# A change to a kernel

A Trainium2 kernel in raw Bass. Each change is traced through the code before it is run; then its result is given, and at the end why.

## The inputs

From the reference program:

~~~python
D_MODEL = 1024
BATCH = 1
SEQ = 256
DEPTH = 1
RET_HEADS = 4
RET_QK_DIM = 128
RET_V_DIM = 256
RET_CHUNK = 128
RET_QK_W = RET_HEADS * RET_QK_DIM
RET_V_W = RET_HEADS * RET_V_DIM
NA_HEADS = 8
NA_HEAD_DIM = 64
NA_W = NA_HEADS * NA_HEAD_DIM
GRID_W = 64
NA_WIN_ROWS = 8
NA_WIN_COLS = 16
NA_Q_BLOCK_COLS = 16
NA_K_BLOCK_COLS = 32
NA_REL_ROWS = 2 * NA_WIN_ROWS - 1
NA_REL_COLS = 2 * NA_WIN_COLS - 1
D_FF = 2816
RMS_EPS = 1e-6
ROPE_BASE = 10000.0
NEG_INF = -1e30
MIX_SPLITS = (RET_QK_W, RET_QK_W, RET_V_W, RET_V_W, NA_W, NA_W, NA_W, D_MODEL, D_MODEL)
MIX_IN_W = sum(MIX_SPLITS)
DEPTH_2 = 2
N_MIXERS = 2
N_A = (DEPTH_2 + 1) // 2
N_B = DEPTH_2 // 2
WIDTH = 3 * D_MODEL // 2
LRU_HEADS = 12
LRU_BLOCK = WIDTH // LRU_HEADS
CONV_A = 4
CONV_B = 3
LRU_C = 8.0
NORM_EPS = 1e-6
_drawn_inputs = setup_inputs
def setup_inputs(seed=0):
    out = dict(first_inputs(seed))
    for name, value in second_inputs(seed + 1).items():
        if name != "x":
            out[name + "_2"] = value
    return out
def setup_inputs(seed=0):
    import zlib
    import numpy as np
    out = dict(_drawn_inputs(seed))
    spreads = {}
    factors = {'na_rel_bias': 8.0,
     'ffn2_post_norm': 3.031,
     'norm_g_2': 3.491,
     'a_conv_b_2': 3.123,
     'a_gate_b_2': 8.0,
     'final_g_2': 2.836}
    for name, (base, spread) in spreads.items():
        noise = np.random.default_rng([zlib.crc32(name.encode()), seed]).standard_normal(out[name].shape)
        drawn = base * np.exp(spread * noise) if base else spread * noise
        out[name] = __import__('jax').numpy.asarray(drawn.astype(out[name].dtype))
    for name, factor in factors.items():
        out[name] = (out[name] * factor).astype(out[name].dtype)
    return out
~~~

## The kernel

This version passes the check below. Parts that the changes do not touch are left out, as marked.

~~~python
from contextlib import ExitStack
import numpy as np
import concourse.bass as bass
from concourse import mybir
F32 = mybir.dt.float32
F32R = mybir.dt.float32r
ALU = mybir.AluOpType
ACT = mybir.ActivationFunctionType
P = 128
S = 256
T = S // P
DM = 1024
KD = DM // P
FF = 2816
W2 = 1536
CH = W2 // P
RH, RQ, RV = 4, 128, 256
# ... lines 18 to 22 left out
BIG = 1e30
UNIT = 512
GROUP = 4 * UNIT
RING = 4
STAGES = [("f1_in", 22), ("f1_out", 11), ("mix_in", 26), ("na_out", 2), ("ret_out", 4), ("mix_out", 4),
          ("f2_in", 22), ("f2_out", 11), ("a_in", 12), ("a_out", 6), ("b_in", 24), ("b_out", 6)]
# ... lines 29 to 51 stand in the diff
                RELEASE.append(("acc", FIRST_ACC[_name] + (_g // 2 if _name.endswith("_in") else 0) + 1))
        else:
            RELEASE.append(("used", 1 + sum(kind == "used" for kind, _ in RELEASE)))
NORMS = [(0, False, 0.0, None), (1, True, 0.5, "f1_out"), (2, True, 1.0, "mix_out"), (3, True, 0.5, "f2_out"),
         (4, False, 1.0, "a_out"), (5, False, 1.0, "b_out")]
NEXT_GROUP = [FIRST_GROUP[name] for name in ("f1_in", "mix_in", "f2_in", "a_in", "b_in")] + [NG]
class Chain:
    def __init__(self, engine, semaphore):
        self.engine, self.semaphore, self.base, self.n = engine, semaphore, 0, 0
# ... lines 61 to 64 left out
def build(nc, weights, x_in, gains, ident_in, rot_in, colmask_in, dist_in, decay_in, lam_in, bias_in, gate_w_in,
          gate_b_in, conv_a_in, conv_ab_in, conv_b_in, out):
    with ExitStack() as ctx:
        base = nc.sbuf_base + (-nc.sbuf_base) % 32
        cursor = [base]
        def at(name, shape, dt, offset):
            return nc.alloc_sbuf_tensor_at(name, shape, dt, offset=offset)
# ... lines 72 to 77 left out
        def sem(name):
            return ctx.enter_context(nc.semaphore(name))
        raw = sb("raw", [P, RING, GROUP])
        w_hi = sb("w_hi", [P, RING, GROUP], F32R)
        w_lo = sb("w_lo", [P, RING, GROUP], F32R)
        xT_hi = sb("xT_hi", [P, KD, S], F32R)
        xT_lo = sb("xT_lo", [P, KD, S], F32R)
# ... lines 85 to 110 left out
        area = cursor[0]
        temp_at = nc.sbuf_usable_end - 4 * T * DM - 64
        temp_at = temp_at() if callable(temp_at) else temp_at
        temp_at -= temp_at % 32
        assert temp_at - area >= 67584, temp_at - area
        tmp = at("tmp", [P, T, DM], F32, temp_at)
        hT_hi = at("hT_hi", [P, FF // P, S], F32R, area)
# ... lines 118 to 123 stand in the diff
        yretT_hi = at("yretT_hi", [P, KD, S], F32R, area)
        yretT_lo = at("yretT_lo", [P, KD, S], F32R, area + 8192)
        rqT = at("rqT", [P, RH, S], F32, area + 16384)
        rkT = at("rkT", [P, RH, S], F32, area + 20480)
        m_ret = at("m_ret", [P, T, DM], F32, area + 16384)
        rv = at("rv", [P, T, RH * RV], F32, area + 24576)
        ynaT_hi = at("ynaT_hi", [P, NH // 2, S], F32R, area + 24576)
        ynaT_lo = at("ynaT_lo", [P, NH // 2, S], F32R, area + 28672)
# ... lines 132 to 156 left out
        acc = ctx.enter_context(nc.psum_tensor("acc", [P, T, 2, UNIT], F32))
        aux = ctx.enter_context(nc.psum_tensor("aux", [P, 4, UNIT], F32))
        landed = [sem(f"landed{i}") for i in range(RING)]
        half_landed, half_hi, half_lo = sem("half_landed"), sem("half_hi"), sem("half_lo")
        hi_done = sem("hi_done")
        lo_done = sem("lo_done")
        group_used = sem("group_used")
        acc_full = [sem(f"acc_full{t}") for t in range(T)]
# ... lines 165 to 170 stand in the diff
        consts_in = sem("consts_in")
        x_landed = [sem(f"x_landed{t}") for t in range(T)]
        ident_landed = sem("ident_landed")
        gain0_landed = sem("gain0_landed")
        gains_in = sem("gains_in")
# ... lines 176 to 203 left out
        ret_acc_full = sem("ret_acc_full")
# ... lines 205 to 217 left out
        def wait_acc_free(pe, t, n):
            a = ACC_ORDER[:n].count("A")
            v = n - a
            if a:
                pe.wait_ge(acc_free_act[t], a)
            if v:
# ... lines 224 to 229 stand in the diff
            sp.dma_start(x[:, 0, :], x_in[0:P, :]).then_inc(x_landed[0], 16)
            sp.dma_start(gain_pre[:], gains[0:1, :].partition_broadcast(P)).then_inc(gain0_landed, 16)
            for g in range(RING):
                if g == 0:
                    sp.dma_start(raw[:, 0, 0:GROUP // 2], weights[0][:, 0:GROUP // 2]).then_inc(half_landed, 16)
                    sp.dma_start(raw[:, 0, GROUP // 2:], weights[0][:, GROUP // 2:]).then_inc(landed[0], 16)
# ... lines 236 to 239 left out
            with sp.Fori(1, NG // RING) as lap:
                for s in range(RING):
                    sp.wait_ge(lo_done, lap * RING + (s + 1 - RING))
                    sp.dma_start(raw[:, s, :], weights[bass.ds(lap * RING + s, 1)].rearrange("a p n -> p (a n)"))\
                        .then_inc(landed[s], 16)
            for g in range(NG // RING * RING, NG):
                sp.wait_ge(lo_done, g + 1 - RING)
                sp.dma_start(raw[:, g % RING, :], weights[g]).then_inc(landed[g % RING], 16)
# ... lines 248 to 254 left out
        def _(pool):
# ... lines 256 to 264 left out
            for dst, src in ((colmask, colmask_in), (conv_a, conv_a_in), (conv_ab, conv_ab_in),
                             (conv_b, conv_b_in), (gate_b, gate_b_in), (rot, rot_in)):
                pool.dma_start(dst[:], src).then_inc(consts_in, 16)
# ... lines 268 to 283 left out
            pool.wait_ge(bank_full, FIRST_FILL["t1"] + 4)
# ... lines 285 to 301 left out
            for n in range(2 * T):
                t = n % T
                pool.wait_ge(acc_free_dve[t], ACC_ORDER[:FIRST_ACC["mix_in"] + 4 + n // T].count("V"))
# ... lines 305 to 319 left out
            def squares(m):
# ... lines 321 to 324 left out
                g.tensor_tensor(a_square[:], four, four, ALU.mult).then_inc(squares_ready, 1)
# ... lines 326 to 332 left out
            pool.wait_ge(lo_done, late)
            g.tensor_tensor(w_lo[:, late % RING], raw[:, late % RING], w_hi[:, late % RING].bitcast(F32), ALU.subtract)\
                .then_inc(lo_done, 1)
# ... lines 336 to 338 left out
        def _(act):
            a = nc.scalar
            step = Chain(act, act_step)
            split = [0]
            def round_group(g, slot=None, wait_used=True):
                slot = g % RING if slot is None else slot
                lap = g // RING if isinstance(g, int) else None
# ... lines 346 to 352 stand in the diff
                    round_group(split[0])
                    split[0] += 1
            def round_in_loop(base_group, i, i0, b, per=4):
                slot = (base_group + b) % RING
# ... lines 357 to 363 stand in the diff
                a.activation(dst, source if source is not None else aux[:, bank], ACT.Copy, scale=scale)\
                    .then_inc(bank_hi, 1)
            def norm(n, post, factor, stage_name):
                def root(t, which):
                    c = which * 2 + t
                    step(a.activation(tmp[:, t], acc[:, t] if which == 0 else x[:, t], ACT.Square,
                                      accum_out=sumsq[:, c:c + 1]))
                    a.activation(std[:, c:c + 1], sumsq[:, c:c + 1], ACT.Sqrt, bias=eps1[:], scale=1.0 / DM)\
                        .then_inc(post_std if which == 0 else pre_std, 1)
                def first(t):
                    if post:
                        act.wait_ge(acc_full[t], FIRST_ACC[stage_name] + 1)
                        root(t, 0)
                def second(t):
                    if post:
                        act.wait_ge(x_ready, 2 * (n - 1) + t + 1)
                    elif n:
                        act.wait_ge(acc_free_dve[t], ACC_ORDER[:FIRST_ACC[stage_name] + 1].count("V"))
# ... lines 382 to 391 left out
                if n == 0:
# ... lines 393 to 395 left out
                    a.activation(w_hi[:, 0, 0:GROUP // 2], raw[:, 0, 0:GROUP // 2], ACT.Copy).then_inc(half_hi, 1)
                    act.wait_ge(landed[0], 16)
                    a.activation(w_hi[:, 0, GROUP // 2:], raw[:, 0, GROUP // 2:], ACT.Copy).then_inc(hi_done, 1)
# ... lines 399 to 424 left out
            def swiglu(which, normed):
                st = f"{which}_in"
                g0, c0, f0 = FIRST_GROUP[st], FIRST_ACC[st], FIRST_FILL[st]
                prods0 = ACC_ORDER[:c0].count("V")
                def silu(j, par, t):
                    act.wait_ge(acc_full[t], c0 + 1 + j)
                    if not (isinstance(j, int) and j == 0 and prods0 == 0):
                        act.wait_ge(acc_free_dve[t], prods0 + j)
                    a.activation(silu_g[:, t], acc[:, t, par, 0:256], ACT.Silu).then_inc(gate_ready[t], 1)
                def hidden_hi(j, par):
# ... lines 435 to 446 stand in the diff
                    silu(0, 0, 1)
                    silu(1, 1, 0)
                else:
                    silu(0, 0, 0)
                    silu(1, 1, 0)
                    round_to(g0 + 5)
                    silu(0, 0, 1)
# ... lines 454 to 473 stand in the diff
                    act.wait_ge(pT_full, s - 1)
                a.activation(prob[:, s % 2], neg_s[:, s % 2], ACT.Exp, bias=neg_max[:, s:s + 1], scale=-1.0,
                             accum_out=prob_sum[:, s:s + 1]).then_inc(p_ready, 1)
            def ret_squares(h):
                act.wait_ge(bank_full, FIRST_FILL["rp"] + h + 1)
# ... lines 479 to 486 left out
            for c in range(13):
                for t in range(T):
# ... lines 489 to 492 left out
                    act.wait_ge(acc_full[t], c0 + c + 1)
                    if c < 2:
                        if c:
                            act.wait_ge(bank_full, FIRST_FILL["nq"] + t + 1)
# ... lines 497 to 502 left out
                    elif c in (7, 8):
                        i = a.activation(y_ret[:, t, (c - 7) * 512:(c - 6) * 512], source, ACT.Tanh, scale=0.5)
                        i.then_inc(gate_ready[t], 1)
                    elif c >= 9:
                        dst, col = (m_ret, c - 9) if c < 11 else (m_na, c - 11)
# ... lines 508 to 540 left out
            g0, c0, f0 = FIRST_GROUP["a_in"], FIRST_ACC["a_in"], FIRST_FILL["a_in"]
            def conv_start(f):
                act.wait_ge(bank_full, f0 + f + 1)
# ... lines 544 to 567 left out
            def stage_columns(c, t):
                act.wait_ge(acc_full[t], c0 + c + 1)
                if c:
                    act.wait_ge(bank_full, f0 + 2 * c)
                if c < 3:
                    act_frees(t, a.activation(a_stage[:, t], acc[:, t, c % 2], ACT.Copy))
                else:
                    a.activation(a_stage[:, t], acc[:, t, c % 2], ACT.Tanh, scale=0.5).then_inc(gate_ready[t], 1)
            def each(do, *numbers):
# ... lines 577 to 628 left out
            g0, c0, f0 = FIRST_GROUP["b_in"], FIRST_ACC["b_in"], FIRST_FILL["b_in"]
# ... lines 630 to 635 left out
            def b_hi(j, par):
                act.wait_ge(b_y_ready, 1 + j)
                dst = yT_hi[:, j, :] if isinstance(j, int) else yT_hi[:, bass.ds(j, 1), :].rearrange("p a q -> p (a q)")
# ... lines 639 to 662 left out
        def _(dve):
            v = nc.vector
            step = Chain(dve, dve_step)
            split = [0]
            def low_group(g, slot):
                dve.wait_ge(hi_done, g + 1)
                v.tensor_tensor(w_lo[:, slot], raw[:, slot], w_hi[:, slot].bitcast(F32), ALU.subtract)\
                    .then_inc(lo_done, 1)
            def low_to(n):
                while split[0] < min(n, NG):
                    low_group(split[0], split[0] % RING)
                    split[0] += 1
            def low_half(g, half):
# ... lines 676 to 683 left out
                if half:
                    i.then_inc(lo_done, 1)
# ... lines 686 to 688 left out
            def low_in_loop(base_group, i, i0, b, per=4):
                low_group(i * per + (base_group + b - i0 * per), (base_group + b) % RING)
            def take_lo(stage_name, q, dst, hi, source, scale=None):
# ... lines 692 to 696 left out
                i.then_inc(bank_free, 1)
            def norm(n, post, factor, stage_name):
                posts = {1: 0, 2: 1, 3: 2}
                after = NEXT_GROUP[n]
                for t in range(T):
                    if n:
                        if t == 0:
                            dve.wait_ge(gains_in, (32, 64, 96, 112, 128)[n - 1])
                        if post:
# ... lines 706 to 709 left out
                            i.then_inc(acc_free_dve[t], 1)
                            dve.wait_ge(acc_free_dve[t], ACC_ORDER[:FIRST_ACC[stage_name] + 1].count("V"))
                            v.scalar_tensor_tensor(x[:, t], tmp[:, t], factor, x[:, t], ALU.mult, ALU.add)\
                                .then_inc(x_ready, 1)
                        else:
                            dve.wait_ge(acc_full[t], FIRST_ACC[stage_name] + 1)
                            v.tensor_tensor(x[:, t], acc[:, t].rearrange("p h n -> p (h n)"), x[:, t], ALU.add)\
                                .then_inc(acc_free_dve[t], 1)
# ... lines 718 to 727 left out
                    for h in range(2):
                        part = slice(h * 512, (h + 1) * 512)
                        v.scalar_tensor_tensor(tmp[:, t, part], x[:, t, part], rstd[:, 2 + t:3 + t],
                                               gain_pre[:, part], ALU.mult, ALU.mult).then_inc(xn_ready, 1)
# ... lines 732 to 767 left out
            def swiglu(which):
                st = f"{which}_in"
                g0, f0, q0 = FIRST_GROUP[st], FIRST_FILL[st], FIRST_SPLIT[st]
                gate0 = {"f1": 0, "f2": GATES_F2}[which]
                def up(j, par, t):
                    dve.wait_ge(gate_ready[t], gate0 + 1 + j)
                    if not (isinstance(j, int) and j < 2):
                        dve.wait_ge(bank_full, f0 - 1 + j)
                    v.tensor_tensor(prod[:, par, t], acc[:, t, par, 256:512], silu_g[:, t], ALU.mult)\
                        .then_inc(acc_free_dve[t], 1)
                def hidden_lo(j, par):
                    chunks = slice(2 * j, 2 * j + 2) if isinstance(j, int) else bass.ds(2 * j, 2)
# ... lines 780 to 791 stand in the diff
                    up(0, 0, 1)
                    up(1, 1, 0)
                else:
                    up(0, 0, 0)
                    up(1, 1, 0)
                    low_to(g0 + 5)
                    up(0, 0, 1)
# ... lines 799 to 813 stand in the diff
            def copy_fill(name, n, copies):
                dve.wait_ge(bank_full, FIRST_FILL[name] + n + 1)
                for k, (dst, src) in enumerate(copies):
                    i = v.tensor_copy(dst, src)
                i.then_inc(bank_free, 1)
            def heads_of(bank):
                return aux[:, bank].rearrange("p (c q) -> p c q", c=4)
            def rotate(t, par, n):
                source = acc[:, t, par].rearrange("p (h s i) -> p h s i", h=RH, s=2)
                turned = rot_b[:, t].rearrange("p (h s i) -> p h s i", h=RH, s=2)
# ... lines 824 to 829 left out
                i.then_inc(acc_free_dve[t], 1)
            for c in range(13):
                for t in range(T):
# ... lines 833 to 849 left out
                    if slot == 5:
                        for tt in range(T):
                            copy_fill("nk", tt, [(nkT[:, :, tt * P:(tt + 1) * P], heads_of(tt))])
                    low_to(g0 + 2 * c + 4 + t)
                    if c in (3, 4):
                        dve.wait_ge(acc_full[t], c0 + c + 1)
                        if c == 3:
                            dve.wait_ge(bank_full, FIRST_FILL["nk"] + t + 1)
                        else:
# ... lines 859 to 865 stand in the diff
                        if c == 8 and t == 1:
                            for tt in range(T):
                                dve.wait_ge(acc_free_dve[tt], ACC_ORDER[:c0 + c + 1].count("V"))
                    if 8 <= slot < 12:
                        name, dst = ("rq", rqT) if slot < 10 else ("rk", rkT)
                        copy_fill(name, t, [(dst[:, :, t * P:(t + 1) * P], heads_of(0))])
                    if 12 <= slot < 16:
                        h = slot - 12
                        dve.wait_ge(bank_full, FIRST_FILL["rs"] + h + 1)
# ... lines 875 to 877 left out
                        v.scalar_tensor_tensor(flat, aux[:, 0], RQ ** -0.5, flat, ALU.mult, ALU.mult)\
                            .then_inc(bank_free, 1)
# ... lines 880 to 886 left out
                    if 0 <= s - 2 < 16:
# ... lines 888 to 892 left out
                        v.tensor_scalar(y_na[:, n // NH, h * ND:(h + 1) * ND], aux[:, 3, 0:ND],
                                        prob_rec[:, n:n + 1], None, ALU.mult).then_inc(o_taken, 1)
# ... lines 895 to 903 left out
                    if 18 <= slot < 22:
# ... lines 905 to 909 left out
                        i.then_inc(bank_free, 1)
                        if h == RH - 1:
                            dve.wait_ge(bank_free, FIRST_FILL["rp"] + RH)
# ... lines 913 to 924 left out
                    if slot in (24, 25):
                        tt = slot - 24
                        cols = slice(tt * P, (tt + 1) * P)
                        for h in range(2):
                            chunks = slice(4 * h, 4 * h + 4)
# ... lines 930 to 932 left out
            for t in range(T):
                dve.wait_ge(acc_full[t], FIRST_ACC["na_out"] + 1)
                dve.wait_ge(acc_free_act[t], ACC_ORDER[:FIRST_ACC["na_out"]].count("A"))
                v.scalar_tensor_tensor(m_na[:, t], m_na[:, t], 1.0, acc[:, t].rearrange("p h n -> p (h n)"),
                                       ALU.add, ALU.mult).then_inc(acc_free_dve[t], 1)
            for t in range(T):
                dve.wait_ge(acc_free_dve[t], ACC_ORDER[:FIRST_ACC["na_out"] + 1].count("V"))
                if t == 1:
                    low_to(FIRST_GROUP["mix_out"] + 2)
                dve.wait_ge(ret_acc_full, t + 1)
# ... lines 943 to 948 left out
                if t == 0:
                    low_to(FIRST_GROUP["mix_out"] + 1)
                else:
                    low_to(FIRST_GROUP["mix_out"] + 4)
                for h in range(2):
                    cols, chunks = slice(t * P, (t + 1) * P), slice(4 * h, 4 * h + 4)
                    take_lo("merged", 2 * t + h, xT_lo[:, chunks, cols], xT_hi[:, chunks, cols], heads_of(2 * t + h),
                            scale=0.5)
            norm(*NORMS[2])
# ... lines 958 to 964 stand in the diff
                    for k in range(2):
                        ch = 2 * f + k
                        i = v.scalar_tensor_tensor(u[:, ch, lag:], aux[:, f % 2, k * S:(k + 1) * S - lag],
                                                   conv_a[:, ch, 3 - lag:4 - lag], u[:, ch, lag:], ALU.mult, ALU.add)
                        if k == 1 and lag < 3:
                            step(i)
                i.then_inc(bank_free, 1)
            def rates(m):
                dve.wait_ge(squares_ready, m + 1)
                v.scalar_tensor_tensor(ri[:, 4 * m:4 * m + 4, 0], a_square[:], 1.0, ri[:, 4 * m:4 * m + 4, 0],
                                       ALU.add, ALU.mult).then_inc(v_ready, 1)
# ... lines 976 to 985 left out
            def gated(n):
                dve.wait_ge(bank_full, f0 + 6 + n + 1)
                if n >= 2:
                    dve.wait_ge(bank_free, f0 + 6 + n - 1)
# ... lines 990 to 997 left out
            def branch_gate(c, t):
                dve.wait_ge(gate_ready[t], gate0 + c - 2)
                v.scalar_tensor_tensor(a_stage[:, t], a_stage[:, t], 1.0, acc[:, t, c % 2], ALU.add, ALU.mult)\
                    .then_inc(acc_free_dve[t], 1)
# ... lines 1002 to 1036 left out
            gated(5)
            gated_lo(4)
            split[0] += 1
            dve.wait_ge(lo_done, split[0])
            gated_lo(5)
            low_to(FIRST_GROUP["a_out"] + 6)
# ... lines 1043 to 1049 stand in the diff
                    dve.wait_ge(bank_full, f0 - 1 + j)
                v.tensor_tensor(b_prod[:, par, t], acc[:, t, par, 0:2 * P], b_gate[:, t], ALU.mult)\
                    .then_inc(acc_free_dve[t], 1)
            def tap(j, k):
                if isinstance(j, int):
                    return conv_b[:, j, k:k + 1]
                return conv_b[:, bass.ds(j, 1), k:k + 1].rearrange("p a b -> p (a b)")
            def b_short_conv(j, par):
                dve.wait_ge(bank_full, f0 + 1 + j)
# ... lines 1059 to 1064 left out
                v.tensor_tensor(b_y[:, par], aux[:, par, 0:S], b_conv[:], ALU.mult).then_inc(b_y_ready, 1)
            def b_lo(j, par):
                dve.wait_ge(bank_hi, q0 + 1 + j)
                one = (slice(j, j + 1) if isinstance(j, int) else bass.ds(j, 1))
                v.tensor_tensor(yT_lo[:, one, :].rearrange("p a q -> p (a q)"), b_y[:, par],
                                yT_hi[:, one, :].rearrange("p a q -> p (a q)").bitcast(F32), ALU.subtract)\
                    .then_inc(bank_free, 1)
# ... lines 1072 to 1102 left out
        def _(pe):
# ... lines 1104 to 1110 left out
            def column_tile(g, slot0, par, t, before_half=None):
                for half in range(2):
                    if before_half:
                        before_half(half)
                    by_halves = isinstance(g, int) and g == 0 and t == 0 and half == 0
                    if by_halves:
                        pe.wait_ge(half_lo, 1)
                    elif t == 0:
                        pe.wait_ge(lo_done, g + (half + 1))
                    for unit in range(4):
                        if by_halves and unit == 2:
                            pe.wait_ge(lo_done, 1)
                        i = product(acc[:, t, par], xT_hi, xT_lo, 4 * half + unit, t, (slot0 + half) % RING, unit,
                                    half == 0 and unit == 0, half == 1 and unit == 3)
                    if t == 1 and half == 0:
                        i.then_inc(group_used, 1)
                i.then_inc(acc_full[t], 1)
            def wait_operand(fills):
                pe.wait_ge(bank_free, fills)
            def out_tile(st, n, t, hi, lo, chunks, target, done, between=None):
                g = FIRST_GROUP[st] + n
                if t == 0:
                    pe.wait_ge(lo_done, g + 1)
# ... lines 1134 to 1141 left out
                elif t == 1:
                    i.then_inc(group_used, 1)
            def acc_target(t, half):
                return acc[:, t, half]
            def norm_transposes(n):
                def run(t):
                    for h in range(2):
                        pe.wait_ge(xn_ready, 4 * n + 2 * t + h + 1)
                        if FIRST_FILL[f"t{n}"]:
                            pe.wait_ge(bank_free, FIRST_FILL[f"t{n}"])
                        for c in range(4):
                            i = m.transpose(aux[:, 2 * t + h, c * P:(c + 1) * P],
                                            tmp[:, t, (4 * h + c) * P:(4 * h + c + 1) * P], ident[:])
# ... lines 1155 to 1167 stand in the diff
                            end = norm if t == 1 and n == groups - 1 else None
                            out_tile(st, n, t, hi, lo, chunks, acc_target, lambda t: (acc_full[t], 1),
                                     (lambda: norm_transposes(norm)(0)) if end else None)
                    if block[0] == 0:
                        after_first()
            def first_columns(n, st):
                run = norm_transposes(n)
                g0 = FIRST_GROUP[st]
                def operand(t):
                    return lambda half: wait_operand(FIRST_FILL[f"t{n}"] + 2 * t + half + 1)
                if n == 0:
                    run(0)
                wait_acc_free(pe, 0, FIRST_ACC[st])
# ... lines 1181 to 1191 left out
                wait_acc_free(pe, 1, FIRST_ACC[st])
                column_tile(g0, g0 % RING, 0, 1, operand(1))
                column_tile(g0 + 2, (g0 + 2) % RING, 1, 1)
            def swiglu(which, n):
                st = f"{which}_in"
                g0, c0, f0 = FIRST_GROUP[st], FIRST_ACC[st], FIRST_FILL[st]
                prods0 = ACC_ORDER[:c0].count("V")
                n_act = ACC_ORDER[:c0].count("A")
                n_dve = c0 - n_act
                def hidden_transposes(j, par):
                    for t in range(T):
                        pe.wait_ge(acc_free_dve[t], prods0 + 1 + j)
                    pe.wait_ge(bank_free, f0 if isinstance(j, int) and j < 2 else f0 - 1 + j)
                    for c in range(2):
                        for t in range(T):
# ... lines 1207 to 1228 stand in the diff
            def transposes(bank, source, n_free):
                pe.wait_ge(bank_free, n_free)
                for c in range(4):
                    i = m.transpose(aux[:, bank, c * P:(c + 1) * P], source[:, c * P:(c + 1) * P], ident[:])
                i.then_inc(bank_full, 1)
            def scores(s):
# ... lines 1235 to 1237 left out
                else:
                    pe.wait_ge(bank_free, FIRST_FILL["nk"] + 2)
# ... lines 1240 to 1257 left out
            def extras(slot):
# ... lines 1259 to 1271 left out
                if 12 <= slot < 16:
                    h = slot - 12
                    pe.wait_ge(bank_free, FIRST_FILL["rs"] + h)
# ... lines 1275 to 1278 left out
                if 18 <= slot < 22:
                    h = slot - 18
                    pe.wait_ge(bank_free, FIRST_FILL["rp"] + h)
# ... lines 1282 to 1313 left out
            for t in range(T):
                wait_acc_free(pe, t, FIRST_ACC["na_out"])
                if t == 0:
                    pe.wait_ge(bank_free, FIRST_FILL["yna"] + 2)
                for n in range(2):
                    out_tile("na_out", n, t, ynaT_hi, ynaT_lo, NH // 2, acc_target, lambda t: (acc_full[t], 1))
# ... lines 1320 to 1329 left out
            pe.wait_ge(bank_free, FIRST_FILL["yret"] + 4)
# ... lines 1331 to 1335 left out
            for t in range(T):
                wait_acc_free(pe, t, FIRST_ACC["mix_out"])
                for n in range(4):
                    pe.wait_ge(bank_free, FIRST_FILL["merged"] + 2 * t + n // 2 + 1)
                    out_tile("mix_out", n, t, xT_hi, xT_lo, KD, acc_target, lambda t: (acc_full[t], 1),
                             (lambda: norm_transposes(2)(0)) if t == 1 and n == 3 else None)
# ... lines 1342 to 1344 left out
            g0, c0, f0 = FIRST_GROUP["a_in"], FIRST_ACC["a_in"], FIRST_FILL["a_in"]
            def pair_transposes(c, banks):
                for k in range(2):
                    f = 2 * c + k
                    pe.wait_ge(bank_free, f0 + max(0, f - 1) if f < 8 else f0 + 6 if f < 10 else f0 + f - 3)
# ... lines 1350 to 1355 left out
            def lru_gates(ch):
                pe.wait_ge(bank_free, f0 + ch // 2 + 1)
# ... lines 1358 to 1384 left out
            out_stage("a_out", yT_hi, yT_lo, CH, lambda n: pe.wait_ge(bank_free, f0 + 6 + n + 1),
                      lambda: staged_transposes(5), 4)
            g0, c0, f0 = FIRST_GROUP["b_in"], FIRST_ACC["b_in"], FIRST_FILL["b_in"]
            n_dve = ACC_ORDER[:c0].count("V")
            def b_transposes(j, par):
                for t in range(T):
                    pe.wait_ge(acc_free_dve[t], n_dve + 1 + j)
                if isinstance(j, int) and j < 2:
                    pe.wait_ge(bank_free, f0)
# ... lines 1394 to 1400 left out
            def b_column(j, par):
                for t in range(T):
                    pe.wait_ge(acc_free_dve[t], n_dve - 1 + j)
# ... lines 1404 to 1408 left out
            with pe.Fori(1, 6) as i:
                for b in range(2):
                    b_column(i * 2 + b, b)
            out_stage("b_out", yT_hi, yT_lo, CH, lambda n: pe.wait_ge(bank_free, f0 + 2 * n + 2),
                      lambda: b_transposes(11, 1))
def _stream(inputs):
    def columns(w, order):
# ... lines 1416 to 1427 stand in the diff
                    for n, c in (("nq", 0), ("nk", 0), ("nv", 0), ("rq", 0), ("rk", 0), ("rv", 0), ("rv", 1),
                                 ("rg", 0), ("rg", 1), ("gr", 0), ("gr", 1), ("gn", 0), ("gn", 1))])
    a_cols = np.array([np.arange(W2 + 512 * c, W2 + 512 * (c + 1)) for c in range(3)]
                      + [np.arange(512 * c, 512 * (c + 1)) for c in range(3)])
# ... lines 1432 to 1440 stand in the diff
    padded = np.pad(rows, ((0, 0), (0, 0), (GW - 1 - REL_C // 2, GW - 1 - REL_C // 2)))
    return np.stack([padded[:, :, GW - 1 - c:2 * GW - 1 - c] for c in range(GW)])
def _by_chunk(v):
    v = np.asarray(v)
    return np.moveaxis(v.reshape(v.shape[:-1] + (CH, P)), (-1, -2), (0, 1))
# ... lines 1446 to 1487 left out
~~~

## The check

Each version is built for the chip and then run in the instruction-level simulator with its race detector on. The run must end, and the outputs must be finite and agree with the reference within bounds. A version can fail by a data race, a semaphore race, a deadlock, NaN or inf, wrong values, a read of memory that it has not written, or a refusal by the build. The simulator fills memory that was never written with NaN and refuses most reads of bytes that still belong to an earlier tile.

## Change 1, to the kernel above

~~~diff
--- before.py
+++ after.py
@@ -29,23 +29,28 @@
 NG = sum(n for _, n in STAGES)
 FIRST_GROUP = {name: sum(n for _, n in STAGES[:i]) for i, (name, _) in enumerate(STAGES)}
 GROUPS = dict(STAGES)
-ACC_READERS = {"f1_in": "V" * 11, "f1_out": "V", "mix_in": "AAAVVAAVVAAAA", "na_out": "V", "mix_out": "V",
-               "f2_in": "V" * 11, "f2_out": "V", "a_in": "AAAVVV", "a_out": "V", "b_in": "V" * 12, "b_out": "V"}
+ACC_READERS = {"f1_in": "V" * 2, "f1_out": "V", "mix_in": "AAAVVAAVVAAAA", "na_out": "V", "mix_out": "V",
+               "f2_in": "V" * 2, "f2_out": "V", "a_in": "AAAVVV", "a_out": "V", "b_in": "V" * 12, "b_out": "V"}
 ACC_ORDER = "".join(ACC_READERS.values())
 FIRST_ACC = {}
 for _name in ACC_READERS:
     FIRST_ACC[_name] = sum(len(v) for k, v in ACC_READERS.items() if k in FIRST_ACC)
-FILL_COUNTS = [("t0", 4), ("f1_in", 11), ("t1", 4), ("nq", 2), ("nk", 2), ("rq", 2), ("rk", 2), ("rs", 4), ("rp", 4),
-               ("yna", 2), ("yret", 4), ("merged", 4), ("t2", 4), ("f2_in", 11), ("t3", 4),
+FILL_COUNTS = [("t0", 4), ("f1_in", 2), ("t1", 4), ("nq", 2), ("nk", 2), ("rq", 2), ("rk", 2), ("rs", 4), ("rp", 4),
+               ("yna", 2), ("yret", 4), ("merged", 4), ("t2", 4), ("f2_in", 2), ("t3", 4),
                ("a_in", 12), ("t4", 4), ("b_in", 12)]
 FIRST_FILL = {name: sum(n for _, n in FILL_COUNTS[:i]) for i, (name, _) in enumerate(FILL_COUNTS)}
-SPLIT_COUNTS = [("t0", 4), ("f1_in", 11), ("t1", 4), ("yna", 2), ("yret", 4), ("merged", 4), ("t2", 4),
-                ("f2_in", 11), ("t3", 4), ("gate", 6), ("t4", 4), ("b_in", 12)]
+SPLIT_COUNTS = [("t0", 4), ("f1_in", 2), ("t1", 4), ("yna", 2), ("yret", 4), ("merged", 4), ("t2", 4),
+                ("f2_in", 2), ("t3", 4), ("gate", 6), ("t4", 4), ("b_in", 12)]
 FIRST_SPLIT = {name: sum(n for _, n in SPLIT_COUNTS[:i]) for i, (name, _) in enumerate(SPLIT_COUNTS)}
+STRAIGHT = 4
+TURNED = 18
+TURNED_BEFORE = {"f1_in": 0, "f2_in": TURNED}
 RELEASE = []
 for _name, _n in STAGES:
     for _g in range(_n):
-        if _name.endswith("_in") and _g % 2 or _name.endswith("_out") and _g == _n - 1:
+        if _name in TURNED_BEFORE and _g >= STRAIGHT:
+            RELEASE.append(("turned", 2 * (TURNED_BEFORE[_name] + _g - STRAIGHT + 1)))
+        elif _name.endswith("_in") and _g % 2 or _name.endswith("_out") and _g == _n - 1:
             if _name == "ret_out":
                 RELEASE.append(("ret", T))
             else:
@@ -118,6 +123,8 @@
         hT_lo = at("hT_lo", [P, FF // P, S], F32R, area + 22528)
         silu_g = at("silu_g", [P, T, 256], F32, area + 45056)
         prod = at("prod", [P, 2, T, 256], F32, area + 47104)
+        silu_c = at("silu_c", [P, 2, S], F32, area + 51200)
+        prod_c = at("prod_c", [P, 2, S], F32, area + 53248)
         nqT = [at(f"nqT{i}", [P, NH // 2, S], F32, area + 4096 * i) for i in range(2)]
         nkT = at("nkT", [P, NH // 2, S], F32, area + 8192)
         nv = at("nv", [P, T, NH * ND], F32, area + 12288)
@@ -165,6 +172,11 @@
         acc_free_act = [sem(f"acc_free_act{t}") for t in range(T)]
         acc_free_dve = [sem(f"acc_free_dve{t}") for t in range(T)]
         gate_ready = [sem(f"gate_ready{t}") for t in range(T)]
+        turned_full = sem("turned_full")
+        silu_ready = sem("silu_ready")
+        prod_ready = sem("prod_ready")
+        chunk_hi = sem("chunk_hi")
+        chunk_lo = sem("chunk_lo")
         bank_full = sem("bank_full")
         bank_hi = sem("bank_hi")
         bank_free = sem("bank_free")
@@ -224,6 +236,8 @@
                 pe.wait_ge(acc_free_dve[t], v)
         def act_frees(t, instruction):
             instruction.then_inc(acc_free_act[t], 1)
+        def turned_bank(b):
+            return acc[:, 1 - b % 4 // 2, b % 2]
         block = ctx.enter_context(nc.Block())
         @block.sync
         def _(sp):
@@ -346,7 +360,8 @@
                 act.wait_ge(landed[slot], 16 * (lap + 1))
                 if g >= RING:
                     kind, n = RELEASE[g - RING]
-                    act.wait_ge({"used": group_used, "acc": acc_full[1], "ret": ret_acc_full}[kind], n)
+                    act.wait_ge({"used": group_used, "acc": acc_full[1], "ret": ret_acc_full,
+                                 "turned": turned_full}[kind], n)
                 a.activation(w_hi[:, slot], raw[:, slot], ACT.Copy).then_inc(hi_done, 1)
             def round_to(n):
                 while split[0] < min(n, NG):
@@ -357,7 +372,9 @@
                 lap0 = (base_group + b) // RING
                 act.wait_ge(landed[slot], (i * (16 * per // RING)) + (16 * (lap0 + 1) - i0 * (16 * per // RING)))
                 kind, n = RELEASE[base_group + b - RING]
-                act.wait_ge({"used": group_used, "acc": acc_full[1]}[kind], i * (per // 2) + (n - i0 * (per // 2)))
+                each = 2 * per if kind == "turned" else per // 2
+                act.wait_ge({"used": group_used, "acc": acc_full[1], "turned": turned_full}[kind],
+                            i * each + (n - i0 * each))
                 a.activation(w_hi[:, slot], raw[:, slot], ACT.Copy).then_inc(hi_done, 1)
             def take_hi(stage_name, n, dst, bank, source=None, scale=1.0):
                 act.wait_ge(bank_full, FIRST_FILL[stage_name] + n + 1)
@@ -435,12 +452,17 @@
                     act.wait_ge(bank_full, f0 + 1 + j)
                     dst = hT_hi[:, bass.ds(2 * j, 2), :] if not isinstance(j, int) else hT_hi[:, 2 * j:2 * j + 2, :]
                     a.activation(dst, aux[:, par].rearrange("p (c q) -> p c q", c=2), ACT.Copy).then_inc(bank_hi, 1)
-                def column(j, par, rounds):
-                    rounds()
-                    silu(j, par, 0)
-                    if not (isinstance(j, int) and j == 0):
-                        hidden_hi(j - 1, 1 - par)
-                    silu(j, par, 1)
+                c_before = TURNED_BEFORE[st]
+                def chunk_silu(n, b):
+                    act.wait_ge(turned_full, n * 2 + (2 * c_before + 1))
+                    if not (isinstance(n, int) and n < 2):
+                        act.wait_ge(prod_ready, n + (c_before - 1))
+                    a.activation(silu_c[:, b % 2], turned_bank(b)[:, 0:S], ACT.Silu).then_inc(silu_ready, 1)
+                def chunk_round(n, b):
+                    act.wait_ge(prod_ready, n + (c_before + 1))
+                    dst = hT_hi[:, STRAIGHT + n, :] if isinstance(n, int) else \
+                        hT_hi[:, bass.ds(n + STRAIGHT, 1), :].rearrange("p a q -> p (a q)")
+                    a.activation(dst, prod_c[:, b % 2], ACT.Copy).then_inc(chunk_hi, 1)
                 if g0 == 0:
                     silu(0, 0, 0)
                     round_to(g0 + 5)
@@ -454,20 +476,31 @@
                 round_to(g0 + 6)
                 silu(1, 1, 1)
                 hidden_hi(0, 0)
-                with act.Fori(1, 5) as i:
-                    for b in range(2):
-                        column(i * 2 + b, b, lambda: [round_in_loop(g0 + 6, i, 1, 2 * b + h) for h in range(2)])
-                split[0] += 16
-                column(10, 0, lambda: round_to(g0 + 24))
+                for n in range(4):
+                    round_to(g0 + 7 + n)
+                    chunk_silu(n, n)
+                    if n == 0:
+                        hidden_hi(1, 1)
+                    else:
+                        chunk_round(n - 1, n - 1)
+                with act.Fori(1, 4) as i:
+                    for b in range(4):
+                        round_in_loop(g0 + 10, i, 1, b)
+                        chunk_silu(i * 4 + b, b)
+                        chunk_round(i * 4 + (b - 1), b + 3)
+                split[0] += 12
+                for n in range(16, TURNED):
+                    round_to(g0 + 7 + n)
+                    chunk_silu(n, n)
+                    chunk_round(n - 1, n - 1)
+                chunk_round(TURNED - 1, TURNED - 1)
                 round_to(g0 + 25)
-                hidden_hi(10, 0)
                 g1, n1 = FIRST_GROUP[f"{which}_out"], GROUPS[f"{which}_out"]
                 round_to(g1 + n1)
                 load_sqrt()
             swiglu("f1", 0)
             norm(*NORMS[1])
             g0, c0 = FIRST_GROUP["mix_in"], FIRST_ACC["mix_in"]
-            gates = [11, 11]
             def exp_step(s):
                 act.wait_ge(s_reduced, s + 1)
                 if s >= 2:
@@ -780,12 +813,19 @@
                     dve.wait_ge(bank_hi, q0 + 1 + j)
                     v.tensor_tensor(hT_lo[:, chunks, :], aux[:, par].rearrange("p (c q) -> p c q", c=2),
                                     hT_hi[:, chunks, :].bitcast(F32), ALU.subtract).then_inc(bank_free, 1)
-                def column(j, par, lows):
-                    lows()
-                    up(j, par, 0)
-                    if not (isinstance(j, int) and j == 0):
-                        hidden_lo(j - 1, 1 - par)
-                    up(j, par, 1)
+                c_before = TURNED_BEFORE[st]
+                def chunk_up(n, b):
+                    dve.wait_ge(silu_ready, n + (c_before + 1))
+                    dve.wait_ge(turned_full, n * 2 + (2 * c_before + 2))
+                    if not (isinstance(n, int) and n < 2):
+                        dve.wait_ge(chunk_lo, n + (c_before - 1))
+                    v.tensor_tensor(prod_c[:, b % 2], turned_bank(b)[:, S:2 * S], silu_c[:, b % 2], ALU.mult)\
+                        .then_inc(prod_ready, 1)
+                def chunk_low(n, b):
+                    dve.wait_ge(chunk_hi, n + (c_before + 1))
+                    dst, hi = (hT_lo[:, STRAIGHT + n, :], hT_hi[:, STRAIGHT + n, :]) if isinstance(n, int) else \
+                        [x[:, bass.ds(n + STRAIGHT, 1), :].rearrange("p a q -> p (a q)") for x in (hT_lo, hT_hi)]
+                    v.tensor_tensor(dst, prod_c[:, b % 2], hi.bitcast(F32), ALU.subtract).then_inc(chunk_lo, 1)
                 if g0 == 0:
                     up(0, 0, 0)
                     low_to(g0 + 5)
@@ -799,15 +839,27 @@
                 low_to(g0 + 6)
                 up(1, 1, 1)
                 hidden_lo(0, 0)
-                with dve.Fori(1, 5) as i:
-                    for b in range(2):
-                        column(i * 2 + b, b, lambda: [low_in_loop(g0 + 6, i, 1, 2 * b + h) for h in range(2)])
-                split[0] += 16
-                column(10, 0, lambda: low_to(g0 + 24))
+                for n in range(4):
+                    low_to(g0 + 7 + n)
+                    chunk_up(n, n)
+                    if n == 0:
+                        hidden_lo(1, 1)
+                    else:
+                        chunk_low(n - 1, n - 1)
+                with dve.Fori(1, 4) as i:
+                    for b in range(4):
+                        low_in_loop(g0 + 10, i, 1, b)
+                        chunk_up(i * 4 + b, b)
+                        chunk_low(i * 4 + (b - 1), b + 3)
+                split[0] += 12
+                for n in range(16, TURNED):
+                    low_to(g0 + 7 + n)
+                    chunk_up(n, n)
+                    chunk_low(n - 1, n - 1)
+                chunk_low(TURNED - 1, TURNED - 1)
                 low_to(g0 + 25)
-                hidden_lo(10, 0)
                 low_to(FIRST_GROUP[f"{which}_out"] + GROUPS[f"{which}_out"])
-            GATES_F2 = 11 + 2
+            GATES_F2 = 2 + 2
             swiglu("f1")
             norm(*NORMS[1])
             g0, c0 = FIRST_GROUP["mix_in"], FIRST_ACC["mix_in"]
@@ -859,7 +911,7 @@
                             dve.wait_ge(bank_full, FIRST_FILL["rq"] + t + 1)
                         rotate(t, par, T * (c - 3) + t)
                     if c in (7, 8):
-                        dve.wait_ge(gate_ready[t], 11 + c - 6)
+                        dve.wait_ge(gate_ready[t], 2 + c - 6)
                         part = y_ret[:, t, (c - 7) * 512:(c - 6) * 512]
                         v.scalar_tensor_tensor(part, part, 1.0, acc[:, t, par], ALU.add, ALU.mult)\
                             .then_inc(acc_free_dve[t], 1)
@@ -958,7 +1010,7 @@
             swiglu("f2")
             norm(*NORMS[3])
             g0, c0, f0 = FIRST_GROUP["a_in"], FIRST_ACC["a_in"], FIRST_FILL["a_in"]
-            gate0 = GATES_F2 + 11
+            gate0 = GATES_F2 + 2
             def conv_rest(f):
                 dve.wait_ge(conv_head, 2 * f + 2)
                 for lag in (1, 2, 3):
@@ -1043,7 +1095,7 @@
             low_to(FIRST_GROUP["b_in"] + 1)
             norm(*NORMS[4])
             g0, c0, f0, q0 = FIRST_GROUP["b_in"], FIRST_ACC["b_in"], FIRST_FILL["b_in"], FIRST_SPLIT["b_in"]
-            gate0 = GATES_F2 + 11 + 3
+            gate0 = GATES_F2 + 2 + 3
             def b_products(j, par, t):
                 dve.wait_ge(gate_ready[t], j * 2 + (gate0 + 2))
                 if not (isinstance(j, int) and j < 2):
@@ -1155,13 +1207,14 @@
                         i.then_inc(bank_full, 1)
                 return run
             def out_stage(st, hi, lo, chunks, wait_chunk=lambda n: None, after_first=lambda: None, norm=None,
-                          last=3):
+                          last=3, free_banks=lambda t: None):
                 groups = chunks // 2
                 blocks = [(0, 1)] + [(n,) for n in range(2, groups - last)] + [tuple(range(groups - last, groups))]
                 for block in blocks:
                     for t in range(T):
                         if block[0] == 0:
                             wait_acc_free(pe, t, FIRST_ACC[st])
+                            free_banks(t)
                         for n in block:
                             if t == 0:
                                 wait_chunk(n)
@@ -1207,22 +1260,41 @@
                             i = m.transpose(aux[:, par, c * S + t * P:c * S + (t + 1) * P],
                                             prod[:, par, t, c * P:(c + 1) * P], ident[:])
                     i.then_inc(bank_full, 1)
-                def column(j, par):
-                    for t in range(T):
-                        pe.wait_ge(acc_free_dve[t], n_dve - 1 + j)
-                        column_tile(g0 + 2 * j, (g0 + 2 * par) % RING, par, t)
-                        if t == 0:
-                            hidden_transposes(j - 1, 1 - par)
+                c_before = TURNED_BEFORE[st]
+                def turned_chunk(c, b):
+                    pe.wait_ge(lo_done, c + (g0 + STRAIGHT + 1))
+                    if isinstance(c, int) and c < 4:
+                        pe.wait_ge(acc_free_dve[1 - c // 2], n_dve + 1 + c % 2)
+                    else:
+                        pe.wait_ge(prod_ready, c + (c_before - 3))
+                    slot = (g0 + STRAIGHT + b) % RING
+                    for half in range(2):
+                        dst = turned_bank(b)[:, half * S:(half + 1) * S]
+                        for k in range(KD):
+                            w = slice(2 * P * k + P * half, 2 * P * k + P * (half + 1))
+                            m.matmul(dst, w_hi[:, slot, w], xT_hi[:, k, :], start=k == 0, stop=False)
+                            m.matmul(dst, w_hi[:, slot, w], xT_lo[:, k, :], start=False, stop=False)
+                            i = m.matmul(dst, w_lo[:, slot, w], xT_hi[:, k, :], start=False, stop=k == KD - 1)
+                        i.then_inc(turned_full, 1)
                 first_columns(n, st)
                 hidden_transposes(0, 0)
-                with pe.Fori(1, 5) as i:
-                    for b in range(2):
-                        column(i * 2 + b, b)
-                column(10, 0)
+                for c in range(4):
+                    turned_chunk(c, c)
+                    if c == 0:
+                        hidden_transposes(1, 1)
+                with pe.Fori(1, 4) as i:
+                    for b in range(4):
+                        turned_chunk(i * 4 + b, b)
+                for c in range(16, TURNED):
+                    turned_chunk(c, c)
                 def wait_chunk(g):
-                    pe.wait_ge(bank_free, f0 + g + 1)
-                out_stage(f"{which}_out", hT_hi, hT_lo, FF // P, wait_chunk, lambda: hidden_transposes(10, 0),
-                          n + 1, 4)
+                    if g < STRAIGHT // 2:
+                        pe.wait_ge(bank_free, f0 + g + 1)
+                    else:
+                        pe.wait_ge(chunk_lo, c_before + 2 * g - STRAIGHT + 2)
+                def free_banks(t):
+                    pe.wait_ge(prod_ready, c_before + (TURNED if t else TURNED - 2))
+                out_stage(f"{which}_out", hT_hi, hT_lo, FF // P, wait_chunk, lambda: None, n + 1, 4, free_banks)
             pe.wait_ge(ident_landed, 16)
             swiglu("f1", 0)
             g0, c0 = FIRST_GROUP["mix_in"], FIRST_ACC["mix_in"]
@@ -1416,12 +1488,16 @@
         w = w.reshape(KD, P, -1)[:, :, order]
         w = w.reshape(2, 4, P, order.shape[0], UNIT).transpose(3, 0, 2, 1, 4)
         return w.reshape(-1, P, GROUP)
+    def chunks(w, order):
+        w = w.reshape(KD, P, -1)[:, :, order]
+        return w.transpose(2, 1, 0, 3).reshape(-1, P, GROUP)
     def rows(w):
         return w.reshape(-1, 2, P, DM).transpose(0, 2, 1, 3).reshape(-1, P, GROUP)
     def blocks(parts, width, at):
         each = at[1] // width
         return np.array([[p * at[1] + b * width + i for p in parts for i in range(width)] for b in range(each)])
-    ff = blocks((0, 1), 256, (0, FF))
+    ff = blocks((0, 1), 256, (0, FF))[:STRAIGHT // 2]
+    ff_chunks = blocks((0, 1), P, (0, FF))[STRAIGHT:]
     mix_starts = {"rq": 0, "rk": 512, "rv": 1024, "rg": 2048, "nq": 3072, "nk": 3584, "nv": 4096,
                   "gr": 4608, "gn": 5632}
     mix = np.array([np.arange(mix_starts[n] + 512 * c, mix_starts[n] + 512 * (c + 1))
@@ -1432,9 +1508,9 @@
     b_cols = blocks((0, 1, 3, 2), P, (0, W2))
     a = {k: np.asarray(v) for k, v in inputs.items()}
     return np.concatenate([
-        columns(a["ffn1_w_in"][0], ff), rows(a["ffn1_w_out"][0]), columns(a["w_mix_in"][0], mix),
+        columns(a["ffn1_w_in"][0], ff), chunks(a["ffn1_w_in"][0], ff_chunks), rows(a["ffn1_w_out"][0]), columns(a["w_mix_in"][0], mix),
         rows(a["w_na_out"][0]), rows(a["w_ret_out"][0]), rows(a["w_mix_out"][0]),
-        columns(a["ffn2_w_in"][0], ff), rows(a["ffn2_w_out"][0]), columns(a["a_w_in_2"][0], a_cols),
+        columns(a["ffn2_w_in"][0], ff), chunks(a["ffn2_w_in"][0], ff_chunks), rows(a["ffn2_w_out"][0]), columns(a["a_w_in_2"][0], a_cols),
         rows(a["a_w_out_2"][0]), columns(a["b_w_in_2"][0], b_cols), rows(a["b_w_out_2"][0])])
 def _bias_windows(rel):
     rows = rel[:, REL_R // 2 - (GR - 1):REL_R // 2 + GR]
~~~

### Trace

1. Hunks in order.
- Constants: f1_in and f2_in go from 11 to 2 in ACC_READERS, FILL_COUNTS and SPLIT_COUNTS. New STRAIGHT=4, TURNED=18, and RELEASE kind "turned".
- New `silu_c` at area+51200 and `prod_c` at area+53248, each [P,2,256] fp32.
- New semaphores turned_full, silu_ready, prod_ready, chunk_hi, chunk_lo.
- `turned_bank(b)` = `acc[:, 1 - b % 4 // 2, b % 2]`.
- ACT rounding waits learn "turned"; ACT swiglu gets chunk_silu and chunk_round; `gates` is removed.
- DVE swiglu gets chunk_up and chunk_low; gate_ready counts go from 11 to 2.
- PE: out_stage gets free_banks; turned_chunk replaces column; wait_chunk uses chunk_lo.
- Host: `chunks` layout for FFN chunks 4..21.

2. Bank map. `b % 4 // 2` gives 0,0,1,1, so b=0..3 map to acc[1,0], acc[1,1], acc[0,0], acc[0,1]. Each is one 2 KiB bank: gate in columns 0:256, up in 256:512. All three engines pass b ≡ chunk number mod 4; `b + 3` for chunk i*4+b-1 has the right parity for prod_c.

3. Layout and counts. `ff` has 11 rows cut to 2, giving 4 groups. `ff_chunks` has 22 rows of 256 indices (128 gate, 128 up) cut to 18. `w[:, :, order]` is (8,128,18,256), transposed to (18,128,8,256): 18 groups of 2048. Total 22, equal to STAGES. PE slices `2*P*k + P*half`, which matches k*256 + half*128. Output is [128 hidden, 256 tokens], the layout of `hT_hi[:, STRAIGHT + n, :]`. The data is right.

4. Accumulation inside one bank. Half 0 opens with start at k=0 and ends before half 1 opens. Half 1's start clears the bank's bits but not its data, and the gate columns get no later matmul. N=256 fp32 fits the bank. Values survive.

5. Space. prod ends at 47104+4096 = 51200, silu_c ends at 53248, prod_c at 55296, under the asserted 67584. Mixer buffers alias the area in lines left out; silu_c and prod_c are each written before they are read.

6. Weight release. f1: g0=0. Group 4+c is released at turned_full = 2(c+1), both halves of chunk c. Loop on ACT: base_group=g0+10, i=1, b=0 gives RELEASE[6] = ("turned", 6), chunk 2, which uses group 6, and group 10 takes its slot 2. `each`=8; i=3, b=3: n=RELEASE[9]=12, plus 16 = 28 = chunk 13, group 17, the slot owner before group 21. Before the loop `round_to(g0 + 7 + 3)` rounds groups up to 9; the loop adds 12 to reach 22; `round_to(g0 + 23)` rounds group 22 after RELEASE[18] = 30. For f2, g0 = 22+11+26+2+4+4 = 69, and the slot `(g0 + STRAIGHT + b) % RING` equals the group mod 4. Consistent.

7. Deadlock? ACT rounds group 6+n before chunk_silu(n); that needs chunk n-2 finished on PE. PE chunk c needs lo_done ≥ c+5 (group c+4, which DVE lowers before chunk_up(c-2)) and prod_ready ≥ c-3 (chunk_up(c-4)). Every wait points backwards. hidden_transposes(1,1) follows chunk 0 on PE and hidden_hi(1,1) follows chunk_silu(0) on ACT. No cycle.

8. First use of the banks. c=0 waits `acc_free_dve[1] ≥ n_dve+1` = up(0,0,1), which read acc[1,0] and itself waited on silu. c=1 waits n_dve+2 = up(1,1,1), acc[1,1]. c=2,3 do likewise for t=0. For c≥4, prod_ready ≥ c-3 means chunk_up(c-4) finished, and that waited on silu_ready for c-4. Reuse is ordered.

9. SBUF double buffers. chunk_silu(n≥2) waits prod_ready ≥ n-1+c_before, the read of silu_c by chunk n-2. chunk_up(n≥2) waits chunk_lo ≥ n-1, chunk_low(n-2), which waited chunk_hi for n-2. chunk_low reads prod_c after chunk_hi, which followed prod_ready. For f2 with n<2 the waits are skipped; turned_full there follows f1_out, whose wait_chunk(10) needs chunk_lo ≥ 18. Closed.

10. Does ACT read a bank while PE still writes it? PE, per half: `i.then_inc(turned_full, 1)`, inside `for half in range(2)`. So turned_full = 2n+1 (f1) after the gate half, 2n+2 after the up half. ACT: `act.wait_ge(turned_full, n * 2 + (2 * c_before + 1))`, then `a.activation(silu_c[:, b % 2], turned_bank(b)[:, 0:S], ACT.Silu)`.
- n=0: ACT waits turned_full ≥ 1 and reads acc[:,1,0,0:256]. At that moment PE begins the 24 matmuls of half 1 into acc[:,1,0,256:512], the same bank, all 128 partitions.
- Do ACT's earlier waits cover it? `round_to(g0 + 7)` rounds group 6, released by RELEASE[2], a "used" count from first_columns. It does not reach chunk 0.
- n=4: round_in_loop waits turned ≥ 6 (chunk 2); chunk_silu waits ≥ 9 and prod_ready ≥ 3, while half 1 ends at 10.
- n=17: waits 35, half 1 ends at 36.
- Half 1 has no wait between it and half 0, so PE does not wait on silu_ready either.
No semaphore orders the ACT read against the half-1 writes in either direction. The Trainium skill, "PSUM — Partial Sum Buffer", states that a TensorE write with a ScalarE read on one bank × quadrant collides even at disjoint columns, and that guarding goes by bank, not by address. The old silu read `acc[:, t, par, 0:256]` only after acc_full, when the whole bank was finished. This access is a bank conflict, unordered for all 36 chunks.

11. DVE side. chunk_up waits silu_ready and turned_full ≥ 2n+2, so it is clear of both ACT and PE on that bank.

12. out_stage. free_banks(0) waits prod_ready ≥ 16: chunks 14, 15 were the last on acc[0]. free_banks(1) waits 18: chunks 16, 17 on acc[1]. wait_chunk(2) needs chunk_lo ≥ 2, hT chunks 4 and 5; g=10 needs 18. g=0,1 need bank_free f0+1, f0+2 from hidden_lo. The removed hidden_transposes(10,0) and hidden_hi/lo(10,0) match the fill counts dropping to 2. norm_transposes waits bank_free ≥ FIRST_FILL["t1"] = 6 = 4+2.

13. gate_ready. f1 gives 2 per t, mix gives 2, so `2 + c - 6` is 3 and 4, GATES_F2=4, a_in starts at 6, b_in at 9. The removed `gates` may have uses in lines left out; these cannot be checked.

14. Weighing. Layout, counts, releases and buffer reuse close. The one open fault is step 10: ACT's Silu read of the gate half is unordered against PE's writes to the up half of the same PSUM bank, first met at chunk 0 of f1. The byte ranges are disjoint, so a detector going only by address would let it through with right values; going by bank it stops the run. The forecast is a PSUM bank conflict.

Verdict before the run: it fails with a data race (chance of passing: 22 in 100).

### Result

The version failed with a data race.

~~~text
PsumBankConflict: PSUM bank conflict (core 0): Activation READ(acc) and the earlier PE WRITE(acc) both use PSUM bank 2, partitions 0-31, and nothing orders them: the earlier instruction is PE instruction #159 and engine Activation is only synchronized with PE instructions through #140.
Prior Instruction I-3079 :  PE Matmult out=[dt.float32@acc_set+1280:[[2048, 128], [1, 256]]] in=[dt.float32r@xT_hi_52_set+1536:[[2048, 128], [1, 256]], dt.float32r@w_hi_50_set+1664:[[8192, 128], [1, 128]]] start_tensor_calc=False stop_tensor_calc=False tile_size=(128, 128) tile_position=(0, 0) 
Current Instruction I-447 : ACT Activation wait:S[turned_full]>=1 out=[dt.float32@silu_c_89_set:[[512, 128], [1, 256]]] in=[dt.float32@acc_set+1024:[[2048, 128], [1, 256]], 0, 1, 0] func=ActivationFunctionType.Silu  update:S[silu_ready]++1
~~~

## Trying a fix

Step 10 found it. Activation I-447 reads acc_set+1024 (gate half) after turned_full>=1. I-3079 writes acc_set+1280 (up half): same bank 2, PE instruction #159, while Activation knows PE only through #140. ACT must wait for both halves, the count chunk_up already uses.

~~~diff
--- before.py
+++ after.py
@@ -455,5 +455,5 @@
                 c_before = TURNED_BEFORE[st]
                 def chunk_silu(n, b):
-                    act.wait_ge(turned_full, n * 2 + (2 * c_before + 1))
+                    act.wait_ge(turned_full, n * 2 + (2 * c_before + 2))
                     if not (isinstance(n, int) and n < 2):
                         act.wait_ge(prod_ready, n + (c_before - 1))
~~~

For all 36 chunks the Silu now follows the second half's last matmul, and reuse of the bank already waits through prod_ready and silu_ready. No cycle arises: chunk n on PE needs group n+4 lowered and prod_ready for chunk n-4, never its own silu. Counts and space stay as they were. The remaining risk is a left-out use of the removed gates, or a mixer buffer aliasing silu_c or prod_c. A pass is likely. Chance of passing: 88 in 100.

The patched version passed the check.

The pass confirms that waiting for both halves removes the bank conflict, and that none of the left-out uses the forecast feared fails the check; the patched version was not run on a chip. The patch cures the fault. It gives up the overlap of the gate half's Silu with the same chunk's up-half matmuls and keeps the turned layout. DVE's own `turned_full` wait in `chunk_up` is now implied by `silu_ready`. No other printed place needs mending.

## Why change 1 failed

The deciding rule is in the Trainium skill, "PSUM — Partial Sum Buffer": two engines on one bank × quadrant collide even at disjoint columns. In the kernel before the change, `silu` waited on `acc_full[t]`, raised after the whole bank was finished. A chip would be harmed when the accesses overlap: that page reports `PSUM_COLLISION`, status 1004 and wrong read data (not run).

The trace in hindsight. Step 10 decided it. The doubt in step 14, address or bank tracking, is settled: the check goes by bank, although the columns are disjoint. Step 5 (aliasing of the area by mixer buffers) and step 13 (uses of the removed `gates`) rested on left-out lines; the patched version keeps both unchanged, so neither fails the check. The trace named no second fault, and the run of the patched version showed none.

To carry over. When a change packs two matmul groups into one PSUM bank and signals after each, check that each ScalarE or VectorE access is ordered against every TensorE write to that bank and quadrant, not just against the writes to its own columns: each such write must either finish before the access or wait for it.
